# A change to a kernel

A Trainium2 kernel in raw Bass. Each change is traced through the code before it is run; then its result is given, and at the end why.

## The inputs

From the reference program:

~~~python
D_MODEL = 1024
BATCH = 1
SEQ = 1024
DEPTH = 1
DEC_BATCH = 1
DEC_SEQ = 64
PAST_LEN = 512
CHUNK = 64
EPS = 1e-6
SSD_HEADS = 8
SSD_HEAD_DIM = 64
SSD_INNER = SSD_HEADS * SSD_HEAD_DIM
SSD_GROUPS = 2
SSD_STATE = 64
CONV_W = 4
CONV_CH = SSD_INNER + 2 * SSD_GROUPS * SSD_STATE
FOX_HEADS = 4
FOX_HEAD_DIM = 64
FOX_INNER = FOX_HEADS * FOX_HEAD_DIM
FOX_BLOCK = 128
MLP_GROUPS = 4
MLP_GROUP_DIM = 64
MLP_INNER = MLP_GROUPS * MLP_GROUP_DIM
MLP_CHUNK = 128
D_MIX = SSD_INNER + FOX_INNER + MLP_INNER
PROJ_SIZES = (SSD_INNER, CONV_CH, SSD_HEADS, FOX_INNER, FOX_INNER, FOX_INNER, FOX_HEADS, MLP_INNER, MLP_INNER)
D_PROJ = SSD_INNER + CONV_CH + SSD_HEADS + 3 * FOX_INNER + FOX_HEADS + 2 * MLP_INNER
PEER_HEADS = 8
PEER_KEYS = 128
PEER_EXPERTS = PEER_KEYS * PEER_KEYS
PEER_D_KEY = 256
PEER_TOPK = 16
PEER_BLOCK = 256
kernel_name = "hymba_ssd_fox_chunkmlp_peer_stream_step"
~~~

The reference program's inputs, by name, type and shape:

~~~text
x_prompt: float32 [1, 1024, 1024]
x_sample: float32 [1, 64, 1024]
c_prompt: float32 [1, 1024]
c_sample: float32 [1, 1024]
cache_fox_k: float32 [1, 1, 512, 4, 64]
cache_fox_v: float32 [1, 1, 512, 4, 64]
cache_fox_logf: float32 [1, 1, 512, 4]
state_ssm: float32 [1, 1, 8, 64, 64]
state_conv: float32 [1, 1, 3, 768]
norm1_g: float32 [1, 1024]
norm2_g: float32 [1, 1024]
w_ada: float32 [1, 1024, 6144]
b_ada: float32 [1, 6144]
w_in: float32 [1, 1024, 2572]
conv_w: float32 [1, 4, 768]
conv_b: float32 [1, 768]
dt_bias: float32 [1, 8]
a_log: float32 [1, 8]
d_skip: float32 [1, 8]
ssd_norm_g: float32 [1, 512]
q_norm_g: float32 [1, 64]
k_norm_g: float32 [1, 64]
fgate_b: float32 [1, 4]
w_s: float32 [1, 4, 128, 128]
b_s: float32 [1, 4, 128]
w_out: float32 [1, 1024, 1024]
peer_wq: float32 [1, 1024, 2048]
peer_keys: float32 [1, 8, 2, 128, 128]
peer_u: float32 [1, 16384, 1024]
peer_v: float32 [1, 16384, 1024]
~~~

## The kernel

This version passes the check below. Parts that the changes do not touch are left out, as marked.

~~~python
from contextlib import ExitStack
import concourse.bass as bass
from concourse import mybir
F32 = mybir.dt.float32
U32 = mybir.dt.uint32
ALU = mybir.AluOpType
ACT = mybir.ActivationFunctionType
X = mybir.AxisListType.X
P = 128
DM = 1024
KD = DM // P
SEQ, TS, PAST = 1024, 64, 512
NT = SEQ // P
NPAST = PAST // P
EPS = 1e-6
H, HD, G, NS = 8, 64, 2, 64
SI = H * HD
NB = 6
FH, FD = 4, 64
CB = 6 * KD
GONE = -1e30
AUG = 97
PH, PK, TK = 8, 128, 16
NSLOT = PH * TK
RING = 8
BATCH = 2
C_XBC, C_Z, C_QK, C_UM, C_VFD = 0, 768, 1280, 1792, 2304
DPROJ = 2572
N_VFD = 268
S_BIAS, S_SIGN, S_ALOG, S_DSKIP, S_GSSD, S_GQ, S_GK, S_BS = 0, 12, 24, 32, 40, 552, 616, 680
class Chain:
    def __init__(self, eng, sem):
        self.eng, self.sem, self.base, self.n = eng, sem, 0, 0
    def __call__(self, ins):
        ins.then_inc(self.sem, 1)
        self.n += 1
        self.eng.wait_ge(self.sem, self.base + self.n)
    def loop(self, i, per, first):
        self.base, self.n = i * per + first, 0
class Steps:
    def __init__(self, eng, sem):
        self.eng, self.sem, self.n = eng, sem, 0
    def mark(self, ins):
        ins.then_inc(self.sem, 1)
        self.n += 1
    def after(self):
        self.eng.wait_ge(self.sem, self.n)
def prev(eng, sem, value):
    if not isinstance(value, int) or value > 0:
        eng.wait_ge(sem, value)
def build(nc, a, o):
    with ExitStack() as ctx:
        sems = {}
        def sb(name, shape, dt=F32):
            return ctx.enter_context(nc.sbuf_tensor(name, shape, dt))
        def sem(name):
            if name not in sems:
                sems[name] = ctx.enter_context(nc.semaphore(name))
            return sems[name]
        bank = [ctx.enter_context(nc.psum_tensor(f"bank{i}", [P, 512], F32)) for i in range(8)]
        xmid = nc.dram_tensor("xmid", [SEQ + P, DM], F32).ap()
        ident, ones, upto, after = (sb(n, [P, P]) for n in ("ident", "ones", "upto", "after"))
        maskq = sb("maskq", [P, P])
        small = sb("small", [P, 684])
        modc = sb("modc", [P, CB, 2])
        gain1, gain2 = sb("gain1", [P, KD, 2]), sb("gain2", [P, KD, 2])
# ... lines 67 to 71 left out
        N_KEYS = 2 * PH * PK
        shared = sb("shared", [P, KD * DPROJ])
        wqT = shared[:, 0:2 * PH * DM].rearrange("p (a n) -> p a n", n=DM)
        keysT = shared[:, 2 * PH * DM:2 * PH * DM + N_KEYS]
        PA = ExitStack()
        def sa(name, shape, dt=F32):
            return PA.enter_context(nc.sbuf_tensor(name, shape, dt))
        with PA:
# ... lines 80 to 101 left out
            E = sa("E", [P, H * P])
# ... lines 103 to 125 left out
            FIRST = lambda n: isinstance(n, int) and n == 0
            T_OF = lambda n: TS if FIRST(n) else P
            HIST = lambda n: n - 1 if n else NPAST
            HB = lambda n: (HIST(n) + 3) // 4
            HIST_BEFORE = lambda n: sum(FH * HB(m) for m in range(n))
            KEYS_BEFORE = lambda n: sum(FH * (HB(m) + 1) for m in range(n))
            KEY_BANK = lambda n, h, c: 5 + h % 3 if HB(n) == 0 else 6 - c if HB(n) == 1 else 5 + (c + 1) % 3
# ... lines 133 to 138 left out
                def ada(c):
                    sp.dma_start(wada[:, c % 2], wv[:, :, 512 * c:512 * c + 512]).then_inc(sem(f"ada_in{c % 2}"), 16)
# ... lines 141 to 196 left out
            def _(pool):
                pool.memset(silc[:, :, :], 0.0).then_inc(sem("silc_clear"), 1)
                for tile, value in ((ident, 0.0), (ones, 1.0), (upto, 1.0), (after, 1.0), (maskq, 0.0)):
                    pool.memset(tile[:, :], value).then_inc(pchain, 1)
                pool.wait_ge(pchain, 5)
                for tile, cmp, fill, step, chan in ((ident, ALU.not_equal, 1.0, -1, 1), (upto, ALU.is_ge, 0.0, 1, -1), (after, ALU.is_gt, 0.0, -1, 1),
                                                    (maskq, ALU.is_ge, GONE, -1, 1)):
                    last = pool.affine_select(out=tile[:, :], in_=tile[:, :], pattern=[[step, P]], compare_op=cmp, fill=fill, base=0, channel_multiplier=chan)
                last.then_inc(s_const, 1)
                pool.memset(vh[:, :, :, :], 0.0).then_inc(pchain, 1)
                pool.memset(st[:, :], 0.0).then_inc(sem("hist_clear"), 1)
                pool.wait_ge(pchain, 6)
                pool.memset(vh[:, :, :, FD:FD + 1], 1.0).then_inc(sem("hist_clear"), 1)
                pool.memset(ka[:, :, :], 0.0).then_inc(pchain, 1)
                pool.memset(qa[:, :, :], 0.0).then_inc(pchain, 1)
                pool.memset(vt[:, :, :], 1.0).then_inc(pchain, 1)
                pool.wait_ge(pchain, 9)
                pool.memset(ka[:, :, 96:97], 1.0).then_inc(pchain, 1)
                pool.memset(qa[:, :, 64:65], 1.0).then_inc(s_init, 1)
                pool.wait_ge(pchain, 10)
                pool.memset(segr[:, 0:8], 0.0).then_inc(s_init, 1)
                then = Chain(pool, sem("pool_steps"))
                mhalf = badac[:, 0:8]
                pool.wait_ge(s_mod, 1)
                then(pool.memset(mhalf, -0.5))
                def power(out, src, mean_of, made, n, done):
                    pool.wait_ge(sem(made), n + 1)
                    then(pool.tensor_scalar(out, src, 1.0 / mean_of, EPS, ALU.mult, ALU.add))
                    pool.tensor_tensor(out, out, mhalf[0:out.shape[0], 0:out.shape[1]], ALU.pow).then_inc(sem(done), 1)
                power(rstd[0:TS, :], ssum[0:TS, :], DM, "x_sq", 0, "rstd")
                for n in range(NT + 1):
                    T = T_OF(n)
                    power(qr[0:T, :], qs[0:T, :], FD, "qk_sum", n, "qk_rstd")
                    power(vr[0:T, :], var[0:T, :], 64, "v_var", n, "v_rstd")
                    if n < NT:
                        power(rstd[:, :], ssum[:, :], DM, "x_sq", n + 1, "rstd")
                    power(yr[0:T, :], ysum[0:T, :], SI, "y_sq", n, "y_rstd")
            @block.tensor
            def _(pe):
                def mod_turned(c):
                    if c == 0:
                        pe.wait_ge(sem("sel"), 1)
                    pe.wait_ge(sem("mod_row"), c + 1)
                    for b in range(4):
                        mm = pe.matmul(bank[2][:, 2 * (4 * c + b):2 * (4 * c + b) + 2], mod_row[c % 2][:, b * P:(b + 1) * P], sel[:, :], start=True, stop=True)
                    mm.then_inc(sem("mod_turned"), 1)
# ... lines 243 to 252 left out
                def turn(out, src, w):
                    return pe.transpose(out, src, ident[0:w, 0:w])
                def x_turned(n):
                    T = T_OF(n)
# ... lines 257 to 372 left out
                    def weigh(h):
                        pe.wait_ge(sem("pT_exp"), KEYS_BEFORE(n) + (HB(n) + 1) * (h + 1))
                        probs, own = ((pT, pT[:, 8, :]), (pT2, pown))[h % 2]
                        for j in range(HT):
                            pe.matmul(bank[2][0:T, h * 65:h * 65 + 65], probs[:, j, 0:T], vh[:, j, h, :], start=(j == 0), stop=False)
                        pe.matmul(bank[2][0:T, h * 65:h * 65 + 65], own[0:T, 0:T], vt[0:T, h, :], start=(HT == 0), stop=True).then_inc(sem("pv"), 1)
# ... lines 379 to 406 left out
            def _(act):
# ... lines 408 to 412 left out
                def x_gained(n):
                    T = T_OF(n)
# ... lines 415 to 506 left out
            def _(dve):
                then = Chain(dve, dchain)
                def bc(ap, shape):
                    return ap.broadcast_to(shape)
# ... lines 511 to 522 left out
                def x_scaled(n):
                    T = T_OF(n)
                    dve.wait_ge(sem("rstd"), n + 1)
                    dve.tensor_scalar(xn[0:T, :], xn[0:T, :], rstd[0:T, 0:1], None, ALU.mult).then_inc(sem("xn"), 1)
                def x_gained(n):
                    T = T_OF(n)
# ... lines 529 to 698 left out
        with ExitStack() as PB:
            def sp_(name, shape, dt=F32):
                return PB.enter_context(nc.sbuf_tensor(name, shape, dt))
# ... lines 702 to 710 left out
            mrow = [rows[:, 0, :], yout[:, :], rows[:, 1, :], xs[1][:, :], rows[:, 2, :], rows[:, 3, :]]
# ... lines 712 to 724 left out
            TB = lambda n: P if n else TS
            SLOTS = lambda n: NSLOT if n else NSLOT // 2
            BEFORE = lambda n: n * NSLOT - NSLOT // 2 if n else 0
            heads = lambda n: PH if n else PH // 2
            flat = lambda ap: ap.rearrange("p h k -> p (h k)")
            NSTAGE = NSLOT // BATCH
            AT_SQUARE, AT_H2, AT_SHIFT, AT_TURN, AT_TURNED = 6, 8, 9, 10, 11
            AT_S, AT_COPY = range(12, 44), (21, 29, 37, 45)
            SEARCH, PER_QUARTER = 22, 8
            AT_GK, AT_INDEX, AT_EXP, AT_GATES = 56, 56, 58, 59
            FOLDS = (0, 1, 2, 3, 8, 9, 10, 11, 4, 5, 6, 7, 12, 13, 14, 15)
            AFTER_TURN, AFTER_S = 9, (12, 15)
            QUARTER = lambda n, c: c if n else (0, 2, 1, 3)[c]
            S_BANK = lambda n, c: 2 + c if n else 4 + c % 2
            TURN_BANK = lambda n: 4 if n else 6
            SUM_BANK = lambda n: 0 if n % 2 else 6
            FINISH_AT = 3
            def row_source(i):
                r, k = divmod(i, KD)
                r = (1, 3, 0, 2, 4, 5)[r]
                return (gain2[:, k, r % 2:r % 2 + 1], modc[:, 24 + k, r % 2:r % 2 + 1], modc[:, 40 + k, r % 2:r % 2 + 1])[r // 2]
            def row_part_of(i):
                r, k = divmod(i, KD)
                return mrow[(1, 3, 0, 2, 4, 5)[r]][:, 512 * (k // 4):512 * (k // 4) + 512]
            def stages(n, j):
                m = NSTAGE * BATCH // SLOTS(n)
                return range(j * m, (j + 1) * m)
            @block.sync
            def _(sp):
                for half in (slice(0, TS), slice(TS, P)):
                    sp.dma_start(xs[0][half, :], xmid[SEQ:SEQ + TS, :]).then_inc(sem("xm_in"), 16)
                for n in range(NT + 1):
                    if n == 0:
                        sp.wait_ge(sem("h2"), 1)
                        sp.dma_start(xs[1][:, :], xmid[0:P, :]).then_inc(sem("xm_in"), 16)
                    sp.wait_ge(sem("y_ready"), n + 1)
                    if n + 2 <= NT:
                        sp.dma_start(xs[n % 2][:, :], xmid[(n + 1) * P:(n + 2) * P, :]).then_inc(sem("xm_in"), 16)
                    if n:
                        sp.dma_start(o["yp"][(n - 1) * P:n * P, :], yout[:, :]).then_inc(sem("y_stored"), 16)
                    else:
                        for c in range(2):
                            sp.dma_start(o["ys"][:, 512 * c:512 * c + 512], yout[TS * c:TS * c + TS, 512 * c:512 * c + 512]).then_inc(sem("y_stored"), 16)
                sp.wait_ge(sem("y_stored"), 16 * (NT + 2))
            @block.gpsimd
            def _(pool):
                pool.iota(iota[:, :], [[1, TK]], base=0, channel_multiplier=0, allow_small_or_imprecise_dtypes=True).then_inc(sem("iota"), 1)
                for n in range(NT + 1):
                    for k in range(SLOTS(n)):
                        if k == 0:
                            pool.wait_ge(sem("routed"), n + 1)
                            pool.sem_inc(sem("pool_fence"), 1)
                        pool.wait_ge(sem("slot_free"), BEFORE(n) + k + 1)
                        pool.sem_inc(sem("pool_fence"), 1)
                        pool.indirect_dma_start(ring[:, k % RING, :], None, a["uv"], bass.IndirectOffsetOnAxis(flat(eidxs[n % 2][:, :, :])[:, k:k + 1], 0)).then_inc(sem(f"landed{k % RING}"), 16)
            @block.tensor
            def _(pe):
                def row_part(i):
                    pe.wait_ge(sem("diag2"), i + 1)
                    if i >= 8:
                        pe.wait_ge(sem("row2_read"), i // 4 - 1)
                    pe.matmul(bank[6 + (i // 4) % 2][:, P * (i % 4):P * (i % 4) + P], ones[:, :], dg[:, i % 2, :], start=True, stop=True).then_inc(sem("row2"), 1)
                def front(n, stage):
                    if stage == AT_TURN:
                        pe.wait_ge(sem("h2"), n + 1)
                        prev(pe, sem("s_copied"), n * 4)
                        for k in range(KD):
                            mm = pe.transpose(bank[TURN_BANK(n) + k // 4][:, (k % 4) * P:(k % 4) * P + P], h2s[n % 2][:, k * P:(k + 1) * P], ident[:, :])
                        mm.then_inc(sem("h2T_mm"), 1)
                    if stage in AT_S:
                        c, k = divmod(AT_S.index(stage), KD)
                        if stage == AT_S[0]:
                            pe.wait_ge(sem("h2T"), n + 1)
                        if n == 0 and c >= 2 and k == 0:
                            pe.wait_ge(sem("s_copied"), c - 1)
                        q = QUARTER(n, c)
                        part = slice(0, P) if n else slice(TS * (c % 2), TS * (c % 2) + TS)
                        mm = pe.matmul(bank[S_BANK(n, c)][part, :], h2T[:, k, part], wk[:, k, 512 * q:512 * q + 512], start=(k == 0), stop=(k == KD - 1),
                                       tile_position=(0, part.start))
                        if k == KD - 1:
                            mm.then_inc(sem("s_mm"), 1)
                def peer(n, j):
                    T = TB(n)
                    if j == 0:
                        prev(pe, sem("sum_read"), n - 1)
                    for k in range(j * BATCH, (j + 1) * BATCH):
                        pe.wait_ge(sem("dg"), BEFORE(n) + k + 1)
                        for c in range(2):
                            at = 0 if n else TS * c
                            mm = pe.matmul(bank[SUM_BANK(n) + c][at:at + T, :], dg[:, k % RING, 0:T], ring[:, k % RING, DM + 512 * c:DM + 512 * c + 512],
                                           start=(k == 0), stop=(k == SLOTS(n) - 1), tile_position=(0, at))
                        mm.then_inc(sem("slot_free"), 1)
                pe.wait_ge(sem("keys_in"), 16)
                pe.wait_ge(sem("wq_in"), 16)
                for at, i in enumerate(FOLDS):
                    b = 2 * (at % 2)
                    if at >= 2:
                        pe.wait_ge(sem("folded"), at - 1)
                    for k in range(KD):
                        mm = pe.matmul(bank[b + k // 4][:, (k % 4) * P:(k % 4 + 1) * P], wqT[:, i, k * P:(k + 1) * P], cand[:, i * PK:(i + 1) * PK], start=True, stop=True)
                    mm.then_inc(sem("fold"), 1)
                    if at < KD:
                        row_part(2 * at)
                        row_part(2 * at + 1)
                    if at == AFTER_TURN:
                        front(0, AT_TURN)
                    for half in range(2):
                        if at == AFTER_S[half]:
                            pe.wait_ge(sem("folded"), 8 * half + 8)
                            for k in range(KD):
                                front(0, AT_S[KD * 2 * half + k])
                                front(0, AT_S[KD * (2 * half + 1) + k])
                for i in range(2 * KD, 6 * KD):
                    row_part(i)
                pe.wait_ge(sem("row2_read"), 12)
                pe.sem_inc(sem("slot_free"), RING)
# ... lines 841 to 847 left out
            def _(act):
                own = Steps(act, sem("act_steps"))
                def front(n, stage):
                    if stage == AT_SQUARE:
                        act.wait_ge(sem("xm_in"), 16 * n + 32)
                        if n >= 2:
                            act.wait_ge(sem("dots"), (BEFORE(n - 2) + SLOTS(n - 2)) // BATCH)
                        own.mark(act.activation(h2s[n % 2][:, :], xs[n % 2][:, :], ACT.Square, accum_out=ss2[:, :]))
                        own.after()
                        own.mark(act.activation(rs2[:, :], ss2[:, :], ACT.Ln, scale=1.0 / DM, bias=EPS))
                        own.after()
                        act.activation(rs2[:, :], rs2[:, :], ACT.Exp, scale=-0.5).then_inc(sem("rs2"), 1)
                    if stage == AT_TURNED:
                        act.wait_ge(sem("h2T_mm"), n + 1)
                        prev(act, sem("s_mm"), n * 4)
                        for c in range(2):
                            ins = act.activation(h2T[:, 4 * c:4 * c + 4, 0:P], bank[TURN_BANK(n) + c][:, :].rearrange("p (j n) -> p j n", j=4), ACT.Copy)
                        ins.then_inc(sem("h2T"), 1)
                    if stage in AT_COPY:
                        c = AT_COPY.index(stage)
                        act.wait_ge(sem("s_mm"), n * 4 + c + 1)
                        prev(act, sem("routed"), n)
                        part, at = (slice(0, P), c) if n else (slice(TS * (c % 2), TS * (c % 2) + TS), c // 2)
                        act.activation(s[part, 512 * at:512 * at + 512], bank[S_BANK(n, c)][part, :], ACT.Copy).then_inc(sem("s_copied"), 1)
                    if stage == AT_EXP:
                        act.wait_ge(sem("best"), n + 1)
                        act.activation(gks[n % 2][:, 0:heads(n), :], gks[n % 2][:, 0:heads(n), :], ACT.Exp).then_inc(sem("gk_exp"), 1)
                def peer(n, j):
                    T = TB(n)
                    token = ident if n else twice
                    gates = flat(gks[n % 2][:, :, :])
                    ks = range(j * BATCH, (j + 1) * BATCH)
                    if j == 0:
                        act.wait_ge(sem("gates"), n + 1)
                    act.wait_ge(sem("dots"), BEFORE(n) // BATCH + j + 1)
                    own.mark(act.activation(ge[:, ks[0]:ks[-1] + 1], dots[:, ks[0]:ks[-1] + 1], ACT.Gelu_apprx_tanh))
                    own.after()
                    for k in ks:
                        ins = act.activation(wt[:, k:k + 1], ge[:, k:k + 1], ACT.Copy, scale=gates[:, k:k + 1])
                    own.mark(ins)
                    own.after()
                    for k in ks:
                        act.activation(dg[:, k % RING, 0:T], token[:, 0:T], ACT.Copy, scale=wt[:, k:k + 1]).then_inc(sem("dg"), 1)
                for at, i in enumerate(FOLDS):
                    b = 2 * (at % 2)
                    act.wait_ge(sem("fold"), at + 1)
                    for c in range(2):
                        ins = act.activation(wk[:, 4 * c:4 * c + 4, i * PK:(i + 1) * PK], bank[b + c][:, :].rearrange("p (k n) -> p k n", k=4), ACT.Copy)
                    ins.then_inc(sem("folded"), 1)
                    if at == 2:
                        front(0, AT_SQUARE)
                    if at == AFTER_TURN:
                        front(0, AT_TURNED)
                    for half in range(2):
                        if at == AFTER_S[half]:
                            front(0, AT_COPY[2 * half])
                            front(0, AT_COPY[2 * half + 1])
                for i in range(2 * KD, 6 * KD):
                    if i == 2 * KD:
                        act.wait_ge(sem("diag2"), i)
                    act.wait_ge(sem("row2"), i - 1)
                    act.activation(dg[:, i % 2, :], ident[:, :], ACT.Identity, scale=row_source(i)).then_inc(sem("diag2"), 1)
                    if i % 4 == 3:
                        act.wait_ge(sem("row2"), i + 1)
                        act.activation(row_part_of(i), bank[6 + (i // 4) % 2][:, :], ACT.Copy).then_inc(sem("row2_read"), 1)
                front(0, AT_EXP)
                for n in range(NT + 1):
                    for j in range(SLOTS(n) // BATCH):
                        peer(n, j)
                        if n < NT:
# ... lines 918 to 920 left out
            def _(dve):
                own = Steps(dve, sem("dve_steps"))
                for i in range(2 * KD):
                    if i >= 2:
                        dve.wait_ge(sem("row2"), i - 1)
                    dve.tensor_scalar(dg[:, i % 2, :], ident[:, :], row_source(i), None, ALU.mult).then_inc(sem("diag2"), 1)
                    if i % 4 == 3:
                        dve.wait_ge(sem("row2"), i + 1)
                        dve.tensor_copy(row_part_of(i), bank[6 + (i // 4) % 2][:, :]).then_inc(sem("row2_read"), 1)
                dve.wait_ge(sem("row2_read"), 4)
                dve.wait_ge(sem("iota"), 1)
                own.mark(dve.tensor_tensor(twice[:, :], ident[:, 0:TS], ident[:, TS:P], ALU.add))
                def top16(vals, work, rows_of, width, step):
                    v, ix = vals
                    half = slice(0, 8) if step < 3 else slice(8, 16)
                    for i in rows_of:
                        seg = work[:, i * width:(i + 1) * width]
                        if step in (0, 3):
                            ins = dve.max(v[:, i, half], seg)
                        elif step in (1, 4):
                            ins = dve.max_index(ix[:, i, half], v[:, i, half], seg)
                        else:
                            ins = dve.match_replace(seg, v[:, i, half], seg, 2 * GONE)
                    own.mark(ins)
# ... lines 945 to 959 left out
                def looked_up(c, i, step):
                    hs, at, e = slice(2 * c, 2 * c + 2), (af, bf)[i], (e1, e2)[i]
                    part = s[:, 512 * c:512 * c + 512]
                    s4 = part.rearrange("p (h a b) -> p h a b", h=2, a=TK)
                    own.after()
                    if step == 0:
                        ins = dve.tensor_tensor(part.rearrange("p (a b) -> p a b", b=TK), at[:, hs].rearrange("p h k -> p (h k)").unsqueeze(2).broadcast_to([P, 2 * TK, TK]),
                                                iota[:, :].unsqueeze(1).broadcast_to([P, 2 * TK, TK]), ALU.is_equal)
                    elif step == 1:
                        ins = dve.tensor_tensor(s4, s4, tf[:, 4 * c:4 * c + 4].rearrange("p (h i) a -> p h i a", i=2)[:, :, i, :].unsqueeze(2).broadcast_to([P, 2, TK, TK]), ALU.mult)
                    else:
                        ins = dve.tensor_reduce(e[:, hs], s4, X, ALU.add)
                    own.mark(ins)
                def search(n, c, step):
                    rows4, heads2 = range(4 * c, 4 * c + 4), range(2 * c, 2 * c + 2)
                    if step == 0:
                        dve.wait_ge(sem("s_copied"), n * 4 + c + 1 if n else 2 * c + 2)
                        top16((tv, ti), s, rows4, PK, 0)
                    elif step < 5:
                        own.after()
                        top16((tv, ti), s, rows4, PK, step)
                    elif step == 5:
                        pairs(c)
                        own.after()
                        top16((bs, bp), cand, heads2, TK * TK, 0)
                    else:
                        for half in (2 * step - 11, 2 * step - 10):
                            own.after()
                            top16((bs, bp), cand, heads2, TK * TK, half)
                def tail(c, step, last):
                    if step == 0:
                        where(c)
                    if last and step < 2:
                        for part in range(3):
                            looked_up(c, step, part)
                    elif not last:
                        if step < 3:
                            looked_up(c, 0, step)
                        elif step == 3:
                            looked_up(c, 1, 0)
                            looked_up(c, 1, 1)
                        else:
                            looked_up(c, 1, 2)
                def front(n, stage):
                    hn = heads(n)
                    ci = 0 if n else 1
                    h2, gk = h2s[n % 2], gks[n % 2]
                    if stage == AT_H2:
                        dve.wait_ge(sem("rs2"), n + 1)
                        own.mark(dve.scalar_tensor_tensor(h2[:, :], xs[n % 2][:, :], rs2[:, 0:1], mrow[ci][:, :], ALU.mult, ALU.mult))
                    if stage == AT_SHIFT:
                        own.after()
                        dve.tensor_tensor(h2[:, :], h2[:, :], mrow[2 + ci][:, :], ALU.add).then_inc(sem("h2"), 1)
                    for c in range(hn // 2):
                        step = stage - SEARCH - PER_QUARTER * c
                        if 8 <= step < 13:
                            tail(c, step - 8, c == hn // 2 - 1)
                        if 0 <= step < 8:
                            search(n, c, step)
                    if stage == AT_GK:
                        own.after()
                        dve.tensor_tensor(gk[:, 0:hn], bs[:, 0:hn], bs[:, 0:hn, 0:1].broadcast_to([P, hn, TK]), ALU.subtract).then_inc(sem("best"), 1)
                    if stage == AT_INDEX:
                        own.after()
                        dve.scalar_tensor_tensor(eidxs[n % 2][:, 0:hn], e1[:, 0:hn], float(PK), e2[:, 0:hn], ALU.mult, ALU.add).then_inc(sem("routed"), 1)
                    if stage == AT_GATES:
                        dve.wait_ge(sem("gk_exp"), n + 1)
                        own.mark(dve.tensor_reduce(gsum[:, 0:hn], gk[:, 0:hn], X, ALU.add))
                        own.after()
                        own.mark(dve.reciprocal(gsum[:, 0:hn], gsum[:, 0:hn]))
                        own.after()
                        dve.tensor_tensor(gk[:, 0:hn], gk[:, 0:hn], gsum[:, 0:hn].unsqueeze(2).broadcast_to([P, hn, TK]), ALU.mult).then_inc(sem("gates"), 1)
                def peer(n, j):
                    for k in range(j * BATCH, (j + 1) * BATCH):
                        sl = k % RING
                        dve.wait_ge(sem(f"landed{sl}"), (BEFORE(n) // RING + k // RING + 1) * 16)
                        ins = dve.tensor_tensor_reduce(ring[:, sl, 0:DM], ring[:, sl, 0:DM], h2s[n % 2][:, :], 1.0, 0.0, ALU.mult, ALU.add, dots[:, k:k + 1])
                    ins.then_inc(sem("dots"), 1)
                def finish(n):
                    T = TB(n)
                    ci = 0 if n else 1
                    dve.wait_ge(sem("slot_free"), BEFORE(n) + SLOTS(n) + RING)
                    if n:
                        dve.wait_ge(sem("y_stored"), n * 16 + 16)
                    for c in range(2):
                        part, cols = slice(0 if n else TS * c, P if n else TS * c + TS), slice(512 * c, 512 * c + 512)
                        ins = dve.tensor_tensor(yout[part, cols], bank[SUM_BANK(n) + c][part, :], mrow[4 + ci][part, cols], ALU.mult)
                    ins.then_inc(sem("sum_read"), 1)
                    dve.wait_ge(sem("sum_read"), n + 1)
                    if n:
                        dve.tensor_tensor(yout[:, :], yout[:, :], xs[n % 2][:, :], ALU.add).then_inc(sem("y_ready"), 1)
                    else:
                        for c in range(2):
                            part, cols = slice(TS * c, TS * c + TS), slice(512 * c, 512 * c + 512)
                            ins = dve.tensor_tensor(yout[part, cols], yout[part, cols], xs[0][part, cols], ALU.add)
                        ins.then_inc(sem("y_ready"), 1)
                for stage in range(NSTAGE):
                    front(0, stage)
                dve.wait_ge(sem("row2_read"), 12)
                for n in range(NT + 1):
                    for j in range(SLOTS(n) // BATCH):
# ... lines 1061 to 1063 left out
                        if n < NT:
# ... lines 1065 to 1067 left out
def kernel(**x):
# ... lines 1069 to 1072 left out
    fold = lambda v: v.reshape(-1, P).T
# ... lines 1074 to 1095 left out
    a = {n: nc.dram_tensor(f"in_{n}", v.shape, F32, kind="ExternalInput").ap() for n, v in arrays.items()}
    o = {n: nc.dram_tensor(f"out_{n}", s, F32, kind="ExternalOutput").ap() for n, s in outs.items()}
# ... lines 1098 to 1102 left out
    heads = lambda s: s.reshape(1, 1, -1, FH, FD)
# ... lines 1104 to 1106 left out
~~~

## The check

Each version is built for the chip and then run in the instruction-level simulator with its race detector on. The run must end, and the outputs must be finite and agree with the reference within bounds. A version can fail by a data race, a semaphore race, a deadlock, NaN or inf, wrong values, a read of memory that it has not written, or a refusal by the build. The simulator fills memory that was never written with NaN and refuses most reads of bytes that still belong to an earlier tile.

## Change 1, to the kernel above

~~~diff
--- before.py
+++ after.py
@@ -708,7 +708,8 @@
             h2T = sp_("h2T", [P, KD, P])
             dg = sp_("dg", [P, RING, P])
             yout = sp_("yout", [P, DM])
-            mrow = [rows[:, 0, :], yout[:, :], rows[:, 1, :], xs[1][:, :], rows[:, 2, :], rows[:, 3, :]]
+            GAIN, SHIFT, GATE_S, GATE_P = range(4)
+            rowdiag = lambda i: (xs[1], yout, h2s[1])[i // KD][:, P * (i % KD):P * (i % KD) + P] if i < 3 * KD else dg[:, i % KD, :]
             iota = sp_("iota", [P, TK])
             twice = sp_("twice", [P, TS])
             tv, tf = sp_("tv", [P, 2 * PH, TK]), sp_("tf", [P, 2 * PH, TK])
@@ -731,21 +732,16 @@
             AT_SQUARE, AT_H2, AT_SHIFT, AT_TURN, AT_TURNED = 6, 8, 9, 10, 11
             AT_S, AT_COPY = range(12, 44), (21, 29, 37, 45)
             SEARCH, PER_QUARTER = 22, 8
-            AT_GK, AT_INDEX, AT_EXP, AT_GATES = 56, 56, 58, 59
+            AT_INDEX, AT_EXP, AT_GATES = 56, 58, 59
             FOLDS = (0, 1, 2, 3, 8, 9, 10, 11, 4, 5, 6, 7, 12, 13, 14, 15)
-            AFTER_TURN, AFTER_S = 9, (12, 15)
-            QUARTER = lambda n, c: c if n else (0, 2, 1, 3)[c]
-            S_BANK = lambda n, c: 2 + c if n else 4 + c % 2
-            TURN_BANK = lambda n: 4 if n else 6
+            NF = len(FOLDS) // 2
             SUM_BANK = lambda n: 0 if n % 2 else 6
             FINISH_AT = 3
+            SECOND_HALF = 2 * TK // BATCH
+            LAST_INDEX, LAST_EXP, LAST_GATES = 9, 10, 11
             def row_source(i):
                 r, k = divmod(i, KD)
-                r = (1, 3, 0, 2, 4, 5)[r]
-                return (gain2[:, k, r % 2:r % 2 + 1], modc[:, 24 + k, r % 2:r % 2 + 1], modc[:, 40 + k, r % 2:r % 2 + 1])[r // 2]
-            def row_part_of(i):
-                r, k = divmod(i, KD)
-                return mrow[(1, 3, 0, 2, 4, 5)[r]][:, 512 * (k // 4):512 * (k // 4) + 512]
+                return (gain2[:, k, 0:1], modc[:, 24 + k, 0:1], modc[:, 40 + k, 1:2], modc[:, 40 + k, 0:1])[r]
             def stages(n, j):
                 m = NSTAGE * BATCH // SLOTS(n)
                 return range(j * m, (j + 1) * m)
@@ -755,7 +751,7 @@
                     sp.dma_start(xs[0][half, :], xmid[SEQ:SEQ + TS, :]).then_inc(sem("xm_in"), 16)
                 for n in range(NT + 1):
                     if n == 0:
-                        sp.wait_ge(sem("h2"), 1)
+                        sp.wait_ge(sem("row2"), 4 * KD)
                         sp.dma_start(xs[1][:, :], xmid[0:P, :]).then_inc(sem("xm_in"), 16)
                     sp.wait_ge(sem("y_ready"), n + 1)
                     if n + 2 <= NT:
@@ -771,8 +767,8 @@
                 pool.iota(iota[:, :], [[1, TK]], base=0, channel_multiplier=0, allow_small_or_imprecise_dtypes=True).then_inc(sem("iota"), 1)
                 for n in range(NT + 1):
                     for k in range(SLOTS(n)):
-                        if k == 0:
-                            pool.wait_ge(sem("routed"), n + 1)
+                        if k == 0 or n == 0 and k == 2 * TK:
+                            pool.wait_ge(sem("routed"), n + 2 if n else k // (2 * TK) + 1)
                             pool.sem_inc(sem("pool_fence"), 1)
                         pool.wait_ge(sem("slot_free"), BEFORE(n) + k + 1)
                         pool.sem_inc(sem("pool_fence"), 1)
@@ -781,26 +777,21 @@
             def _(pe):
                 def row_part(i):
                     pe.wait_ge(sem("diag2"), i + 1)
-                    if i >= 8:
+                    if i >= 8 and i % 4 == 0:
                         pe.wait_ge(sem("row2_read"), i // 4 - 1)
-                    pe.matmul(bank[6 + (i // 4) % 2][:, P * (i % 4):P * (i % 4) + P], ones[:, :], dg[:, i % 2, :], start=True, stop=True).then_inc(sem("row2"), 1)
+                    pe.matmul(bank[6 + (i // 4) % 2][:, P * (i % 4):P * (i % 4) + P], ones[:, :], rowdiag(i), start=True, stop=True).then_inc(sem("row2"), 1)
                 def front(n, stage):
                     if stage == AT_TURN:
                         pe.wait_ge(sem("h2"), n + 1)
                         prev(pe, sem("s_copied"), n * 4)
                         for k in range(KD):
-                            mm = pe.transpose(bank[TURN_BANK(n) + k // 4][:, (k % 4) * P:(k % 4) * P + P], h2s[n % 2][:, k * P:(k + 1) * P], ident[:, :])
+                            mm = pe.transpose(bank[4 + k // 4][:, (k % 4) * P:(k % 4) * P + P], h2s[n % 2][:, k * P:(k + 1) * P], ident[:, :])
                         mm.then_inc(sem("h2T_mm"), 1)
                     if stage in AT_S:
                         c, k = divmod(AT_S.index(stage), KD)
                         if stage == AT_S[0]:
                             pe.wait_ge(sem("h2T"), n + 1)
-                        if n == 0 and c >= 2 and k == 0:
-                            pe.wait_ge(sem("s_copied"), c - 1)
-                        q = QUARTER(n, c)
-                        part = slice(0, P) if n else slice(TS * (c % 2), TS * (c % 2) + TS)
-                        mm = pe.matmul(bank[S_BANK(n, c)][part, :], h2T[:, k, part], wk[:, k, 512 * q:512 * q + 512], start=(k == 0), stop=(k == KD - 1),
-                                       tile_position=(0, part.start))
+                        mm = pe.matmul(bank[2 + c][:, :], h2T[:, k, 0:P], wk[:, k, 512 * c:512 * c + 512], start=(k == 0), stop=(k == KD - 1))
                         if k == KD - 1:
                             mm.then_inc(sem("s_mm"), 1)
                 def peer(n, j):
@@ -816,28 +807,47 @@
                         mm.then_inc(sem("slot_free"), 1)
                 pe.wait_ge(sem("keys_in"), 16)
                 pe.wait_ge(sem("wq_in"), 16)
-                for at, i in enumerate(FOLDS):
-                    b = 2 * (at % 2)
+                def fold(at):
+                    i, b = FOLDS[at], 2 * (at % 2)
                     if at >= 2:
                         pe.wait_ge(sem("folded"), at - 1)
+                        pe.wait_ge(sem("folded_dve"), min(at - 1, NF))
                     for k in range(KD):
                         mm = pe.matmul(bank[b + k // 4][:, (k % 4) * P:(k % 4 + 1) * P], wqT[:, i, k * P:(k + 1) * P], cand[:, i * PK:(i + 1) * PK], start=True, stop=True)
                     mm.then_inc(sem("fold"), 1)
-                    if at < KD:
-                        row_part(2 * at)
-                        row_part(2 * at + 1)
-                    if at == AFTER_TURN:
-                        front(0, AT_TURN)
-                    for half in range(2):
-                        if at == AFTER_S[half]:
-                            pe.wait_ge(sem("folded"), 8 * half + 8)
-                            for k in range(KD):
-                                front(0, AT_S[KD * 2 * half + k])
-                                front(0, AT_S[KD * (2 * half + 1) + k])
-                for i in range(2 * KD, 6 * KD):
+                def sample_scores(half):
+                    pe.wait_ge(sem("folded"), NF * (half + 1))
+                    if half:
+                        pe.wait_ge(sem("s_copied"), 2)
+                    for k in range(KD):
+                        for c in range(2):
+                            q, part = 2 * c + half, slice(TS * c, TS * c + TS)
+                            mm = pe.matmul(bank[4 + c][part, :], h2T[:, k, part], wk[:, k, 512 * q:512 * q + 512], start=(k == 0), stop=(k == KD - 1), tile_position=(0, TS * c))
+                            if k == KD - 1:
+                                mm.then_inc(sem("s_mm"), 1)
+                for at in range(NF):
+                    fold(at)
+                pe.wait_ge(sem("x_normed"), 1)
+                for k in range(KD):
+                    mm = pe.transpose(bank[6 + k // 4][:, (k % 4) * P:(k % 4) * P + P], h2s[0][:, k * P:(k + 1) * P], ident[:, :])
+                mm.then_inc(sem("h2T_mm"), 1)
+                fold(NF)
+                pe.wait_ge(sem("folded_dve"), NF)
+                pe.wait_ge(sem("h2T"), 1)
+                pe.wait_ge(sem("h2T_low"), 1)
+                sample_scores(0)
+                for k in range(KD):
+                    mm = pe.transpose(bank[6 + k // 4][:, (k % 4) * P:(k % 4) * P + P], h2T[:, k, :], ident[:, :])
+                mm.then_inc(sem("h2_back"), 1)
+                for at in range(NF + 1, 2 * NF):
+                    fold(at)
+                pe.wait_ge(sem("folded"), 2 * NF)
+                pe.sem_inc(sem("slot_free"), RING)
+                sample_scores(1)
+                pe.wait_ge(sem("h2"), 1)
+                for i in range(4 * KD):
                     row_part(i)
-                pe.wait_ge(sem("row2_read"), 12)
-                pe.sem_inc(sem("slot_free"), RING)
+                pe.wait_ge(sem("row2_read"), 8)
                 for n in range(NT + 1):
                     for j in range(SLOTS(n) // BATCH):
                         peer(n, j)
@@ -859,26 +869,25 @@
                         act.activation(rs2[:, :], rs2[:, :], ACT.Exp, scale=-0.5).then_inc(sem("rs2"), 1)
                     if stage == AT_TURNED:
                         act.wait_ge(sem("h2T_mm"), n + 1)
-                        prev(act, sem("s_mm"), n * 4)
+                        act.wait_ge(sem("s_mm"), n * 4)
                         for c in range(2):
-                            ins = act.activation(h2T[:, 4 * c:4 * c + 4, 0:P], bank[TURN_BANK(n) + c][:, :].rearrange("p (j n) -> p j n", j=4), ACT.Copy)
+                            ins = act.activation(h2T[:, 4 * c:4 * c + 4, 0:P], bank[4 + c][:, :].rearrange("p (j n) -> p j n", j=4), ACT.Copy)
                         ins.then_inc(sem("h2T"), 1)
                     if stage in AT_COPY:
                         c = AT_COPY.index(stage)
                         act.wait_ge(sem("s_mm"), n * 4 + c + 1)
-                        prev(act, sem("routed"), n)
-                        part, at = (slice(0, P), c) if n else (slice(TS * (c % 2), TS * (c % 2) + TS), c // 2)
-                        act.activation(s[part, 512 * at:512 * at + 512], bank[S_BANK(n, c)][part, :], ACT.Copy).then_inc(sem("s_copied"), 1)
+                        act.wait_ge(sem("routed"), n + 1)
+                        act.activation(s[:, 512 * c:512 * c + 512], bank[2 + c][:, :], ACT.Copy).then_inc(sem("s_copied"), 1)
                     if stage == AT_EXP:
-                        act.wait_ge(sem("best"), n + 1)
-                        act.activation(gks[n % 2][:, 0:heads(n), :], gks[n % 2][:, 0:heads(n), :], ACT.Exp).then_inc(sem("gk_exp"), 1)
+                        act.wait_ge(sem("best"), n + 2)
+                        act.activation(gks[n % 2][:, :, :], gks[n % 2][:, :, :], ACT.Exp).then_inc(sem("gk_exp"), 1)
                 def peer(n, j):
                     T = TB(n)
                     token = ident if n else twice
                     gates = flat(gks[n % 2][:, :, :])
                     ks = range(j * BATCH, (j + 1) * BATCH)
-                    if j == 0:
-                        act.wait_ge(sem("gates"), n + 1)
+                    if j == 0 or n == 0 and j == SECOND_HALF:
+                        act.wait_ge(sem("gates"), n + 2 if n else j // SECOND_HALF + 1)
                     act.wait_ge(sem("dots"), BEFORE(n) // BATCH + j + 1)
                     own.mark(act.activation(ge[:, ks[0]:ks[-1] + 1], dots[:, ks[0]:ks[-1] + 1], ACT.Gelu_apprx_tanh))
                     own.after()
@@ -888,46 +897,67 @@
                     own.after()
                     for k in ks:
                         act.activation(dg[:, k % RING, 0:T], token[:, 0:T], ACT.Copy, scale=wt[:, k:k + 1]).then_inc(sem("dg"), 1)
-                for at, i in enumerate(FOLDS):
-                    b = 2 * (at % 2)
+                def folded(at):
+                    i, b = FOLDS[at], 2 * (at % 2)
                     act.wait_ge(sem("fold"), at + 1)
-                    for c in range(2):
+                    for c in range(1 if at < NF else 2):
                         ins = act.activation(wk[:, 4 * c:4 * c + 4, i * PK:(i + 1) * PK], bank[b + c][:, :].rearrange("p (k n) -> p k n", k=4), ACT.Copy)
                     ins.then_inc(sem("folded"), 1)
-                    if at == 2:
-                        front(0, AT_SQUARE)
-                    if at == AFTER_TURN:
-                        front(0, AT_TURNED)
-                    for half in range(2):
-                        if at == AFTER_S[half]:
-                            front(0, AT_COPY[2 * half])
-                            front(0, AT_COPY[2 * half + 1])
-                for i in range(2 * KD, 6 * KD):
-                    if i == 2 * KD:
-                        act.wait_ge(sem("diag2"), i)
-                    act.wait_ge(sem("row2"), i - 1)
-                    act.activation(dg[:, i % 2, :], ident[:, :], ACT.Identity, scale=row_source(i)).then_inc(sem("diag2"), 1)
-                    if i % 4 == 3:
-                        act.wait_ge(sem("row2"), i + 1)
-                        act.activation(row_part_of(i), bank[6 + (i // 4) % 2][:, :], ACT.Copy).then_inc(sem("row2_read"), 1)
-                front(0, AT_EXP)
+                def sample_copied(half):
+                    for c in range(2):
+                        part = slice(TS * c, TS * c + TS)
+                        act.wait_ge(sem("s_mm"), 2 * half + c + 1)
+                        act.activation(s[part, 512 * half:512 * half + 512], bank[4 + c][part, :], ACT.Copy).then_inc(sem("s_copied"), 1)
+                def sample_exp(half):
+                    hs = slice(2 * half, 2 * half + 2)
+                    act.wait_ge(sem("best"), half + 1)
+                    act.activation(gks[0][:, hs, :], gks[0][:, hs, :], ACT.Exp).then_inc(sem("gk_exp"), 1)
+                folded(0)
+                folded(1)
+                front(0, AT_SQUARE)
+                for at in range(2, NF):
+                    folded(at)
+                act.wait_ge(sem("h2T_mm"), 1)
+                for k in range(4, KD):
+                    ins = act.activation(h2T[:, k, :], bank[7][:, (k - 4) * P:(k - 3) * P], ACT.Identity, scale=gain2[:, k, 1:2], bias=modc[:, 24 + k, 1:2])
+                ins.then_inc(sem("h2T"), 1)
+                folded(NF)
+                sample_copied(0)
+                act.wait_ge(sem("h2_back"), 1)
+                for c in range(2):
+                    ins = act.activation(h2s[0][:, 512 * c:512 * c + 512], bank[6 + c][:, :], ACT.Copy)
+                ins.then_inc(sem("h2"), 1)
+                for at in range(NF + 1, 2 * NF):
+                    folded(at)
+                sample_exp(0)
+                sample_copied(1)
+                for i in range(0, 4 * KD, 4):
+                    act.wait_ge(sem("row2"), i + 4)
+                    act.activation(rows[:, i // KD, P * (i % KD):P * (i % KD) + 512], bank[6 + (i // 4) % 2][:, :], ACT.Copy).then_inc(sem("row2_read"), 1)
                 for n in range(NT + 1):
                     for j in range(SLOTS(n) // BATCH):
                         peer(n, j)
+                        if n == 0 and j == LAST_EXP:
+                            sample_exp(1)
                         if n < NT:
                             for stage in stages(n, j):
                                 front(n + 1, stage)
             @block.vector
             def _(dve):
                 own = Steps(dve, sem("dve_steps"))
-                for i in range(2 * KD):
-                    if i >= 2:
-                        dve.wait_ge(sem("row2"), i - 1)
-                    dve.tensor_scalar(dg[:, i % 2, :], ident[:, :], row_source(i), None, ALU.mult).then_inc(sem("diag2"), 1)
-                    if i % 4 == 3:
-                        dve.wait_ge(sem("row2"), i + 1)
-                        dve.tensor_copy(row_part_of(i), bank[6 + (i // 4) % 2][:, :]).then_inc(sem("row2_read"), 1)
-                dve.wait_ge(sem("row2_read"), 4)
+                for at in range(NF):
+                    i, b = FOLDS[at], 2 * (at % 2)
+                    for d in range(4 * at, 4 * at + 4):
+                        dve.tensor_scalar(rowdiag(d), ident[:, :], row_source(d), None, ALU.mult).then_inc(sem("diag2"), 1)
+                    dve.wait_ge(sem("fold"), at + 1)
+                    dve.tensor_copy(wk[:, 4:8, i * PK:(i + 1) * PK], bank[b + 1][:, :].rearrange("p (k n) -> p k n", k=4)).then_inc(sem("folded_dve"), 1)
+                    if at == NF - 2:
+                        dve.wait_ge(sem("rs2"), 1)
+                        dve.tensor_scalar(h2s[0][:, :], xs[0][:, :], rs2[:, 0:1], None, ALU.mult).then_inc(sem("x_normed"), 1)
+                dve.wait_ge(sem("h2T_mm"), 1)
+                for k in range(4):
+                    ins = dve.tensor_scalar(h2T[:, k, :], bank[6][:, k * P:(k + 1) * P], gain2[:, k, 1:2], modc[:, 24 + k, 1:2], ALU.mult, ALU.add)
+                ins.then_inc(sem("h2T_low"), 1)
                 dve.wait_ge(sem("iota"), 1)
                 own.mark(dve.tensor_tensor(twice[:, :], ident[:, 0:TS], ident[:, TS:P], ALU.add))
                 def top16(vals, work, rows_of, width, step):
@@ -1000,35 +1030,37 @@
                             looked_up(c, 1, 1)
                         else:
                             looked_up(c, 1, 2)
+                def chosen(n, hs):
+                    gk, nh = gks[n % 2], hs.stop - hs.start
+                    own.after()
+                    dve.scalar_tensor_tensor(eidxs[n % 2][:, hs], e1[:, hs], float(PK), e2[:, hs], ALU.mult, ALU.add).then_inc(sem("routed"), 1)
+                    dve.tensor_tensor(gk[:, hs], bs[:, hs], bs[:, hs, 0:1].broadcast_to([P, nh, TK]), ALU.subtract).then_inc(sem("best"), 1)
+                def gated(n, hs, times):
+                    gk, nh = gks[n % 2], hs.stop - hs.start
+                    dve.wait_ge(sem("gk_exp"), times)
+                    own.mark(dve.tensor_reduce(gsum[:, hs], gk[:, hs], X, ALU.add))
+                    own.after()
+                    own.mark(dve.reciprocal(gsum[:, hs], gsum[:, hs]))
+                    own.after()
+                    dve.tensor_tensor(gk[:, hs], gk[:, hs], gsum[:, hs].unsqueeze(2).broadcast_to([P, nh, TK]), ALU.mult).then_inc(sem("gates"), 1)
                 def front(n, stage):
-                    hn = heads(n)
-                    ci = 0 if n else 1
                     h2, gk = h2s[n % 2], gks[n % 2]
                     if stage == AT_H2:
                         dve.wait_ge(sem("rs2"), n + 1)
-                        own.mark(dve.scalar_tensor_tensor(h2[:, :], xs[n % 2][:, :], rs2[:, 0:1], mrow[ci][:, :], ALU.mult, ALU.mult))
+                        own.mark(dve.scalar_tensor_tensor(h2[:, :], xs[n % 2][:, :], rs2[:, 0:1], rows[:, GAIN, :], ALU.mult, ALU.mult))
                     if stage == AT_SHIFT:
                         own.after()
-                        dve.tensor_tensor(h2[:, :], h2[:, :], mrow[2 + ci][:, :], ALU.add).then_inc(sem("h2"), 1)
-                    for c in range(hn // 2):
+                        dve.tensor_tensor(h2[:, :], h2[:, :], rows[:, SHIFT, :], ALU.add).then_inc(sem("h2"), 1)
+                    for c in range(4):
                         step = stage - SEARCH - PER_QUARTER * c
                         if 8 <= step < 13:
-                            tail(c, step - 8, c == hn // 2 - 1)
+                            tail(c, step - 8, c == 3)
                         if 0 <= step < 8:
                             search(n, c, step)
-                    if stage == AT_GK:
-                        own.after()
-                        dve.tensor_tensor(gk[:, 0:hn], bs[:, 0:hn], bs[:, 0:hn, 0:1].broadcast_to([P, hn, TK]), ALU.subtract).then_inc(sem("best"), 1)
                     if stage == AT_INDEX:
-                        own.after()
-                        dve.scalar_tensor_tensor(eidxs[n % 2][:, 0:hn], e1[:, 0:hn], float(PK), e2[:, 0:hn], ALU.mult, ALU.add).then_inc(sem("routed"), 1)
+                        chosen(n, slice(0, PH))
                     if stage == AT_GATES:
-                        dve.wait_ge(sem("gk_exp"), n + 1)
-                        own.mark(dve.tensor_reduce(gsum[:, 0:hn], gk[:, 0:hn], X, ALU.add))
-                        own.after()
-                        own.mark(dve.reciprocal(gsum[:, 0:hn], gsum[:, 0:hn]))
-                        own.after()
-                        dve.tensor_tensor(gk[:, 0:hn], gk[:, 0:hn], gsum[:, 0:hn].unsqueeze(2).broadcast_to([P, hn, TK]), ALU.mult).then_inc(sem("gates"), 1)
+                        gated(n, slice(0, PH), n + 2)
                 def peer(n, j):
                     for k in range(j * BATCH, (j + 1) * BATCH):
                         sl = k % RING
@@ -1036,14 +1068,12 @@
                         ins = dve.tensor_tensor_reduce(ring[:, sl, 0:DM], ring[:, sl, 0:DM], h2s[n % 2][:, :], 1.0, 0.0, ALU.mult, ALU.add, dots[:, k:k + 1])
                     ins.then_inc(sem("dots"), 1)
                 def finish(n):
-                    T = TB(n)
-                    ci = 0 if n else 1
                     dve.wait_ge(sem("slot_free"), BEFORE(n) + SLOTS(n) + RING)
                     if n:
                         dve.wait_ge(sem("y_stored"), n * 16 + 16)
                     for c in range(2):
                         part, cols = slice(0 if n else TS * c, P if n else TS * c + TS), slice(512 * c, 512 * c + 512)
-                        ins = dve.tensor_tensor(yout[part, cols], bank[SUM_BANK(n) + c][part, :], mrow[4 + ci][part, cols], ALU.mult)
+                        ins = dve.tensor_tensor(yout[part, cols], bank[SUM_BANK(n) + c][part, :], rows[part, GATE_P if n else GATE_S, cols], ALU.mult)
                     ins.then_inc(sem("sum_read"), 1)
                     dve.wait_ge(sem("sum_read"), n + 1)
                     if n:
@@ -1053,14 +1083,31 @@
                             part, cols = slice(TS * c, TS * c + TS), slice(512 * c, 512 * c + 512)
                             ins = dve.tensor_tensor(yout[part, cols], yout[part, cols], xs[0][part, cols], ALU.add)
                         ins.then_inc(sem("y_ready"), 1)
-                for stage in range(NSTAGE):
-                    front(0, stage)
-                dve.wait_ge(sem("row2_read"), 12)
+                def sample_second(j):
+                    if j < 8:
+                        search(0, 1, j)
+                    elif j < LAST_INDEX + 1:
+                        tail(1, j - 8, True)
+                    if j == LAST_INDEX:
+                        chosen(0, slice(2, 4))
+                    if j == LAST_GATES:
+                        gated(0, slice(2, 4), 2)
+                for step in range(8):
+                    search(0, 0, step)
+                tail(0, 0, True)
+                tail(0, 1, True)
+                chosen(0, slice(0, 2))
+                gated(0, slice(0, 2), 1)
+                dve.wait_ge(sem("h2"), 1)
                 for n in range(NT + 1):
                     for j in range(SLOTS(n) // BATCH):
                         peer(n, j)
                         if n and j == FINISH_AT:
                             finish(n - 1)
+                        if n == 0 and j <= LAST_GATES:
+                            sample_second(j)
+                        if n == 0 and j == 4:
+                            dve.wait_ge(sem("row2_read"), 8)
                         if n < NT:
                             for stage in stages(n, j):
                                 front(n + 1, stage)
~~~

### Trace

1. Hunks in order.
- `mrow` goes. `rowdiag` places 32 diagonals in xs[1], yout, h2s[1], dg; the rows are GAIN, SHIFT, GATE_S, GATE_P of `rows`.
- Constants: QUARTER, S_BANK, TURN_BANK, AT_GK go; NF=8, SECOND_HALF=16, LAST_INDEX/EXP/GATES = 9/10/11 arrive. `row_source` has four rows.
- SP: the xs[1] load waits row2 32, not h2 1.
- Pool: `routed` counts two sample halves.
- PE: fold(at) waits folded and folded_dve; sample transposes go to banks 6,7, sample scores to 4,5, a back transpose to 6,7; the RING credit moves earlier.
- ACT: takes half of folds 0..7, gains for k 4..7, copies h2 back, copies all rows.
- DVE: diagonals, bank b+1 of folds 0..7, x_normed, gains for k 0..3; `chosen`, `gated`, `sample_second`.

2. Fold banks. Even `at` uses banks 0,1; odd uses 2,3. fold(2) waits folded 1 and folded_dve 1, so fold 0 has been read by both engines. fold(8) waits 7 and min(7,8)=7, so fold 6 is read. fold(9) waits 8 and 8, so fold 7 is read. From fold(10) on, banks come from folds that ACT alone copied. Within a fold below 8, ACT reads bank b and DVE bank b+1, so they never share a bank; wk is split into k 0:4 and 4:8. No collision.

3. Are all 32 diagonals made, with legal places? `range(4 * at, 4 * at + 4)` over 8 trips gives 0..31. i=0..7 lie in xs[1], 8..15 in yout, 16..23 in h2s[1], 24..31 in dg slots 0..7. Sources: gain2 column 0, modc 24+k column 0, modc 40+k column 1, then column 0. The earlier order put column 1 with the sample, so GATE_S takes 1 and GATE_P takes 0. Correct.

4. Who overwrites a diagonal before PE reads it? xs[1]: SP waits row2 32. h2s[1]: ACT's Square for tile 1 follows its own wait row2 32 (i=28, i+4). dg: ACT's peer follows the same wait. yout: finish(0) runs on DVE after `row2_read` 8, met at n=0, j=4. All closed.

5. Sample normalisation. ACT squares into h2s[0] after xm_in 32; the third load cannot fill that count, since it waits row2 32. DVE writes h2s[0] after rs2 1 and increments x_normed. PE turns it into banks 6,7. DVE reads bank 6 and ACT bank 7, each after h2T_mm 1, writing h2T k 0..3 and 4..7. Gain and shift stand as [P,1] values on the feature partition with sample column 1, giving x·rs·gain+shift as before. Two fp32 pointer scalars share a dtype, as the Trainium skill's scalar-operand page asks, and there is one PSUM tensor input.

6. Does the back transpose hit banks still being read? PE waits `h2T` 1 and `h2T_low` 1 before sample_scores(0), so both reads of 6,7 have finished. ACT then copies banks 6,7 to h2s[0] after h2_back 1; PE's earlier read of h2s[0] ended with h2T_mm. `pe.wait_ge(sem("h2"), 1)` stands before row_part(0), so rows enter bank 6 only after that copy. DVE waits h2 1 before peers read h2s[0].

7. Sample scores. Half 0 uses q=0 and 2, wk columns from i 0..3 and 8..11: exactly the first eight FOLDS. folded 8 and folded_dve 8 are both waited. Half 1 uses q=1 and 3 after folded 16, and s_copied 2 frees banks 4,5. ACT copies partition halves to s columns 0:512, then 512:1024, raising s_copied to 2 and 4, the counts that search(0,c) waits for (2c+2).

8. DVE searches half 0 while PE folds 9..15 still read keys in cand. Is that a race? top16 on cand for c=0 uses heads 0,1 at width 256, columns 0:512, keys i 0..3, consumed by folds 0..3. The outstanding folds use i=5,6,7,12..15, columns 640 upward. For c=1, columns 512:1024 are keys 4..7, and s_copied 4 follows fold 15. Bodies of `pairs` and `where` are left out; the visible column use is disjoint.

9. The last rows: row_part(8) waits row2_read 1, freeing bank 6; i=12 waits 2, freeing bank 7; i=28 waits 6. Waiting only at i%4==0 suffices, because one group fills one bank. ACT reads only after row2 i+4, when PE has moved to the other bank. Row targets are rows[:, i//8, 0:512] or 512:1024. PE waits row2_read 8 before the sums use 6,7.

10. Shifted counters. routed, best, gk_exp and gates each get 2 from the sample, then 1 per tile, so tile n ends at n+2. Pool waits routed 1 at k=0, 2 at k=32, and 3 for n=1. ACT waits gates 1, 2 at j=16, then 3. AT_COPY waits routed n+1: for n=1 that is 2, the whole sample. AT_EXP waits best 3, gated waits gk_exp 3. These agree; s_mm, s_copied and h2T still count 4, 4 and 1 for the sample.

11. Can the sample's second half deadlock? DVE searches at j=0..7, does tail steps at j=8 and 9 with chosen at 9, and gates at 11. ACT's sample_exp(1) follows peer(0,10) and needs best 2 from DVE j=9. DVE peer(0,9) needs slots 18 and 19; with 8 credits PE must have finished 12, namely through j=5. At j=11 DVE needs gk_exp 2, which needs only dots 11 and best 2. Tile 1 search begins at stage 22, j=11, waiting s_copied 5 from ACT stage 21 at j=10, fed by PE stage 19 at j=9. No cycle.

12. Start-up cycle? ACT does sample_exp(0) before sample_copied(1); DVE reaches best 1 with only s_copied 2, given earlier. DVE's gated waits gk_exp 1, given once fold 15 is copied. PE needs DVE only for diagonals, folded_dve, x_normed and h2T_low, all before the search. It ends.

13. The early credit: `pe.sem_inc(sem("slot_free"), RING)` stands behind folded 16, so every wqT read has finished even if ring reuses that space (its allocation is left out). Pool also needs routed. Disjoint gks and eidxs heads 0:2 against 2:4 cover the overlap with running gathers and peers.

14. rows reads: front(1, AT_H2) is stage 8 at j=4, and the row2_read 8 wait stands just before it. h2T's overwrite for tile 1 waits s_mm 4, later on PE than the back transpose.

15. No fault found. The riskiest access is reusing banks 6,7 for transpose, back transpose, rows and sums; h2T, h2T_low, h2 and row2_read 8 close it. The residue is the unseen body of `pairs`/`where` beside the later folds. The forecast is a pass.

Verdict before the run: it passes the check (chance of passing: 86 in 100).

### Result

The version passed the check. It also gave the right result on a Trainium2 chip.

## Why change 1 passed

A near version failed with a data race:

~~~text
RaceCondition: Single-core race (core 0)
WRITE(shared) without proper synchronization with prior op READ(shared) which is PE instruction #2149, but this WRITE is only synchronized with PE instructions through #2148. The current op is SDMA packets on SWDGE queue 0 (qPoolDynamic) engines 0,1,2,3,4,5,6,7,8,9,10,11,12,13,14,15 (#7 on engine 0).
Prior Instruction I-10731 :  PE Matmult wait:S[folded_dve]>=8 out=[dt.float32@bank0_set:[[512, 128], [1, 128]]] in=[dt.float32@shared_set+18176:[[20576, 128], [1, 128]], dt.float32@shared_set+14336:[[20576, 128], [1, 128]]] start_tensor_calc=True stop_tensor_calc=True tile_size=(128, 128) tile_position=(0, 0) 
[cut]
~~~

From that version to this one:

~~~diff
--- before.py
+++ after.py
@@ -842,4 +842,5 @@
                 for at in range(NF + 1, 2 * NF):
                     fold(at)
+                pe.wait_ge(sem("folded"), 2 * NF)
                 pe.sem_inc(sem("slot_free"), RING)
                 sample_scores(1)
~~~

The likeliest place to break was the early ring credit. `pe.sem_inc(sem("slot_free"), RING)` frees Pool to gather into `ring`, and the message shows those packets writing `shared`, where the folds still read. The PSUM page states that the sequencer waits only for earlier engine instructions to be dispatched, not completed, so an increment issued after `fold(15)` says nothing about its matmuls.

What is known without the new line: `fold(15)` waits `folded` 14, so folds 0 to 13 are complete. The message fits: the unordered read is a matmul waiting `folded_dve` 8, with operands at 14336 = 14·1024 and 18176 = 16384 + 14·128, the first matmul of fold 14. Ordering reached only the instruction before it. Pool's `routed` wait does not help; of the work on PE and ACT it needs nothing later than `s_copied` 2, which comes from the first half's scores, issued before `fold(9)`.

`pe.wait_ge(sem("folded"), 2 * NF)` closes it. ACT's sixteenth `folded` follows `fold` 16, carried by the last matmul itself. In the kernel before the change, the credit followed `row2_read` 12, whose last increments ACT makes only after all its folds. The harm of the race on a chip: not run.

The trace in hindsight. Step 13 decided it: the credit stands behind `folded` 16. It hedged with "even if ring reuses that space", since the allocation is left out; the near version's message confirms that the packets write `shared`. The final step ranked banks 6 and 7 as riskiest, while the near version broke at the credit.

Step 11 has one false phrase: "which needs only dots 11 and best 2". On ACT's queue `sample_exp(1)` also stands behind `gates` 1, `xm_in` 48, `h2T_mm` 2 and `s_mm` 4; all are met, so no cycle follows.

Step 8 rested partly on the left-out `pairs` and `where`; the pass settles that doubt for the simulator.

To carry over. When a PE `sem_inc` that lets DMA overwrite an operand region is moved earlier, check that a wait tied to the completion of the last reading matmul, or an explicit drain, stands before it; issue order on the queue is not enough.
